# A change to a kernel

A Trainium2 kernel in raw Bass. Each change is traced through the code before it is run; then its result is given, and at the end why.

## The inputs

From the reference program:

~~~python
D_MODEL = 1024
BATCH = 1
SEQ = 1024
DEPTH = 1
DEC_BATCH = 8
DEC_SEQ = 1
PAST_LEN = 8192
PAGE_SIZE = 128
D_MIX = D_MODEL
ATTN_WIDTH = D_MIX // 2
S5_WIDTH = D_MIX - ATTN_WIDTH
HEAD_DIM = 64
V_DIM = 2 * HEAD_DIM
N_HEADS = ATTN_WIDTH // V_DIM
ROT_DIM = HEAD_DIM // 4
ROPE_THETA = 500000.0
Q_BLOCK = 128
S5_GROUP = 16
S5_GROUPS = S5_WIDTH // S5_GROUP
S5_STATE = 64
N_GROUPS_MOE = 4
EXP_PER_GROUP = 8
N_EXPERTS = N_GROUPS_MOE * EXP_PER_GROUP
TOP_K_IN_GROUP = 2
D_EXPERT = D_MODEL // 4
PROJ_COLS = 2 * N_HEADS * HEAD_DIM * 2 + N_HEADS * V_DIM + S5_WIDTH
EPS = 1e-5
NEG_INF = -1e30
kernel_name = "hymba_diffattn_s5_hmoe_step"
~~~

The reference program's inputs, by name, type and shape:

~~~text
x_prompt: float32 [1, 1024, 1024]
x_sample: float32 [8, 1, 1024]
cache_k: float32 [1, 640, 128, 8, 64]
cache_v: float32 [1, 640, 128, 4, 128]
state_s5_re: float32 [1, 8, 32, 64]
state_s5_im: float32 [1, 8, 32, 64]
page_table: int32 [8, 64]
ln1_g: float32 [1, 1024]
w_in: float32 [1, 1024, 2048]
lambda_q1: float32 [1, 64]
lambda_k1: float32 [1, 64]
lambda_q2: float32 [1, 64]
lambda_k2: float32 [1, 64]
subln_g: float32 [1, 128]
s5_a_re: float32 [1, 32, 64]
s5_a_im: float32 [1, 32, 64]
s5_log_dt: float32 [1, 32]
s5_b_re: float32 [1, 32, 64, 16]
s5_b_im: float32 [1, 32, 64, 16]
s5_c_re: float32 [1, 32, 16, 64]
s5_c_im: float32 [1, 32, 16, 64]
s5_d: float32 [1, 512]
w_glu: float32 [1, 512, 512]
b_glu: float32 [1, 512]
w_out: float32 [1, 1024, 1024]
ln2_g: float32 [1, 1024]
w_router_group: float32 [1, 1024, 4]
b_router_group: float32 [1, 4]
w_router_expert: float32 [1, 4, 1024, 8]
b_router_expert: float32 [1, 4, 8]
w_gate: float32 [1, 32, 1024, 256]
w_up: float32 [1, 32, 1024, 256]
w_down: float32 [1, 32, 256, 1024]
ln_f_g: float32 [1024]
~~~

## The kernel

This version passes the check below. Parts that the changes do not touch are left out, as marked.

~~~python
import numpy as np
import concourse.bass as bass
from concourse import mybir
from contextlib import ExitStack
SEQ, NB, D = 1024, 8, 1024
TT = SEQ + NB
KD = D // 128
NT = SEQ // 128
H, HD, VD = 4, 64, 128
QKW = 2 * H * HD
PROJ = 4 * QKW
NPAGE, PG = 64, 128
POOL = NB * NPAGE * 5 // 4
RING = 16
GRP = 8
TURNS = NPAGE // RING
SPP = 4
NPASS = NB // SPP
UPB = NPAGE // GRP
# ... lines 20 to 46 left out
QP = 4
PARTS = GRP // QP
def psum_keys(unit):
    k, a = unit[0], unit[1:]
    first = len(a) > 1 and a[-1] == 0
    return {
        "stats": [(("ss",), 2)], "dqkv": [(("dp",), 1)], "dprep": [(("rep",), 2), (("dqt",), 1)],
        "u": [(("u",) + a[:2], 1)] if first else [],
        "k": [(("k",) + a[:1], 1)] if first else [], "kt": [(("kT",) + a, 1)],
        "v": [(("v",) + a[:1], 1)] if first else [],
        "q": [(("q",) + a[:1], 1)] if first else [], "qt": [(("qT",) + a, 1)],
# ... lines 58 to 63 left out
        "out": [(("o",) + a[:2], 1)] if first or a == (NT,) else [],
# ... lines 65 to 68 left out
def streams():
    dec = []
    for x in range(NPASS):
        for t in range(TURNS):
            for g in range(2):
                for y in range(SPP):
                    dec.append((("K", x, t, g, y), 1.95, [(("ov", SPP * x - 1), 0.8)] if x else []))
        dec += [(("m1", x), 0.8, [(dec[-1][0], 0.9)]), (("m2", x), 0.3, [(("m1", x), 3.3)]),
                (("m3", x), 0.3, [(("m2", x), 1.0)]), (("pt", x), 2.3, [(("m3", x), 3.2)])]
        for y in range(SPP):
            b = SPP * x + y
            for t in range(TURNS):
# ... lines 81 to 85 left out
            dec.append((("ov", b), 0.4, [(("V", x, y, TURNS - 1, 1), 1.5)]))
# ... lines 87 to 90 left out
    half = 3.56
    proj = []
    for n in range(4):
        for a in range(2):
            proj += [(("u", n, a, f), half, []) for f in range(2)]
    for i in range(NT):
        proj += [(("k", i, f), half, []) for f in range(2)]
        if i:
            proj.append((("kt", i - 1), 0.6, [(("k", i - 1, 1), 3.5)]))
    proj.append((("v", 0, 0), half, []))
    proj.append((("kt", NT - 1), 0.6, [(("k", NT - 1, 1), 3.5)]))
    proj.append((("v", 0, 1), half, []))
    for i in range(1, NT):
        proj += [(("v", i, f), half, []) for f in range(2)]
    qs = []
    for i in range(NT):
        x = [(("qt", i - 2), 1.5)] if i >= 2 else [(("v", NT - 1, 1), 0)]
        qs += [(("q", i, 0), half, x), (("q", i, 1), half, [])]
    qt = [(("qt", i), 0.6, [(("q", i, 1), 3.5)] + ([(("S", i - 1, H - 1), 0)] if i else [])) for i in range(NT)]
    S, C, T, O = [], [], [], []
    heads = [(i, h) for i in range(NT) for h in range(H)]
    for n, (i, h) in enumerate(heads):
# ... lines 113 to 135 left out
    for n in range(4):
        late += [(("glu", n, a), half, [(("ld1",), 14.0)]) for a in range(2)]
# ... lines 138 to 140 left out
    for i in range(NT):
        x = [(("ld3",), 9.0), (("glu", 4, 0), 2.5), (("ot", NT - 1), 1.0)]
        late += [(("out", i, a, f), half, x) for a in range(2) for f in range(2)]
# ... lines 144 to 151 left out
def hold(unit):
    k, w = unit[0], 0.128 * (unit[1] + 1) if len(unit) > 1 else 0
    return {"S": 3.0 + 3.0 * w, "T": 0.5 + 0.8 * w, "O": 0.5, "pt": 1.3, "bY": 5.0, "bP": 1.5, "bK": 1.6,
            "bX": 0.8, "q": 0.8, "k": 0.8, "v": 0.8, "hT": 1.5, "out": 1.0}.get(k, 1.0)
def make_plan():
# ... lines 157 to 162 left out
    def place(unit):
        p, spots = nxt, []
        for key, n in psum_keys(unit):
# ... lines 166 to 170 left out
    while True:
        heads = []
        for rank, k in enumerate(lists):
            if at[k] < len(lists[k]):
                unit, cost, after = lists[k][at[k]]
                if all(x in end for x, _ in after):
                    ready = max([end[x] + lag for x, lag in after] + [0.0])
                    if unit[0] in "KV":
                        ready = max(ready, land[len(gone)] + 0.3, due)
                    ready = max([ready] + [free[b] for p, n in place(unit)[1] for b in range(p, p + n)])
# ... lines 181 to 185 left out
        unit, cost, _ = lists[k][at[k]]
        at[k] += 1
        t = max(t, ready) + cost
        end[unit] = t
        nxt, spots = place(unit)
        for p, n in spots:
            for b in range(p, p + n):
                free[b] = t + hold(unit)
                later = ("bG",) + unit[1:] if unit[0] == "bY" else unit[:-1] + (1,) if unit[0] in HALVES and len(unit) > 2 else None
# ... lines 195 to 197 left out
        for b in kept.get(unit, []):
            free[b] = t + 1.0
        if unit[0] in "KV":
# ... lines 201 to 204 left out
        plan.append(unit)
    return plan
def banks(plan):
    spot, held, count, p = {}, [None] * BANKS, [0] * BANKS, 0
    for unit in plan:
        for key, n in psum_keys(unit):
# ... lines 211 to 218 left out
def hymba_step(nc, io):
# ... lines 220 to 222 left out
    PLAN = [u + x for u in make_plan() for x in ([(p,) for p in range(PARTS)] if u[0] in ("K", "V") else [()])]
    SPOT, USES = banks(PLAN)
    POW = {}
    for unit in PLAN:
        if unit[0] in ("stats", "dout", "hn") or (unit[0] == "O" and unit[2] == H - 1):
            POW[unit] = len(POW)
    ctx = ExitStack()
    with ctx:
        def sb(name, shape, dt=f32):
            return ctx.enter_context(nc.sbuf_tensor(name, shape, dt))
        def sem(name):
            return ctx.enter_context(nc.semaphore(name))
# ... lines 235 to 243 left out
        ring = sb("ring", [128, RING, 512])
        dv = sb("dv", [NB, QKW])
        qpad = sb("qpad", [128, H, NB, 32])
        knT = sb("knT", [128, H, NB])
        sall = sb("sall", [128, TURNS, 512])
# ... lines 249 to 251 left out
        wmap = sb("wmap", [128, SPP + 1, H])
# ... lines 253 to 325 left out
        R = [region(b, SEQ, "p (t n) -> p t n", t=NT) for b in (21504, 22528)]
# ... lines 327 to 329 left out
        xmf, ringf = xm[:, :, :].rearrange("p k n -> p (k n)"), ring[:, :, :].rearrange("p a n -> p (a n)")
        WX = [region(21504, 6144), ringf[:, 0:6144], region(9216, 6144), xmf[:, 0:6144]]
        Wgu = [w[:, 0:4096].rearrange("p (k n) -> p k n", k=KD) for w in WX]
        Wdn = [w[:, 4096:6144].rearrange("p (k n) -> p k n", k=2) for w in WX]
        hg = [qpad[:, :, :, :].rearrange("p h b n -> p (h b n)"), ringf[:, 6144:7168]]
        hgT = [x.rearrange("p (k n) -> p k n", k=KD) for x in (region(28280, 1024), xmf[:, 6144:7168])]
        yb = [region(15360 + 1024 * s, 1024) for s in range(2)]
        tg, he, heT_ = ([region(17408 + 512 * a + 256 * s, 256) for s in range(2)] for a in range(3))
        lnf = region(19456, D)
        yg = [[w[:, 2048 * s + 1024 * c:2048 * s + 1024 * c + 1024] for c in range(2)]
              for w in (WX[2], WX[0], WX[3]) for s in range(3)]
        SC = ctx.enter_context(nc.psum_tensor("SC", [128, 512], f32))
        OD = ctx.enter_context(nc.psum_tensor("OD", [128, 512], f32))
        nkP, mxT, mbP, lP, aP = OD[0:32, 0:NB], OD[0:1, 128:256], OD[:, 256:257], OD[:, 257:258], OD[:, 260:264]
        WA = ctx.enter_context(nc.psum_tensor("WA", [128, 512 * BANKS], f32))
        W = [WA[:, 1024 * i:1024 * i + 1024] for i in range(3)]
        ps_full = [sem(f"ps_full{i}") for i in range(BANKS)]
        ps_free = [sem(f"ps_free{i}") for i in range(BANKS)]
        s_cst, s_lamv, s_lam = sem("s_cst"), sem("s_lamv"), sem("s_lam")
        s_wk = [sem(f"s_wk{k}") for k in range(KD)]
        s_xk = [sem(f"s_xk{k}") for k in range(KD)]
        s_pg = [sem(f"s_pg{k}") for k in range(RING // QP)]
        s_pgfree = sem("s_pgfree")
        s_tab = sem("s_tab")
        s_sq, s_sqread, s_xg, s_rstd, s_rep = sem("s_sq"), sem("s_sqread"), sem("s_xg"), sem("s_rstd"), sem("s_rep")
        s_dq, s_drope, s_dst, s_qbd = sem("s_dq"), sem("s_drope"), sem("s_dst"), sem("s_qbd")
        s_u = sem("s_u")
        s_k, s_q, s_v, s_kr, s_qr, s_kT, s_qT = (sem(x) for x in (
            "s_k", "s_q", "s_v", "s_kr", "s_qr", "s_kT", "s_qT"))
        s_kst = [sem(f"s_kst{n}") for n in range(2)]
        s_vst = sem("s_vst")
        s_mx, s_exp, s_comb, s_ATs, s_att = sem("s_mx"), sem("s_exp"), sem("s_comb"), sem("s_ATs"), sem("s_att")
        s_ms, s_rs = sem("s_ms"), sem("s_rs")
        s_mix = sem("s_mix")
        s_score, s_evac, s_nk, s_m1, s_mT, s_mrep, s_mb, s_nb, s_pexp = (sem(x) for x in (
            "s_score", "s_evac", "s_nk", "s_m1", "s_mT", "s_mrep", "s_mb", "s_nb", "s_pexp"))
        s_l, s_lP, s_ptw, s_pv, s_o4, s_aP, s_ad, s_ad2, s_dmix = (sem(x) for x in (
            "s_l", "s_lP", "s_ptw", "s_pv", "s_o4", "s_aP", "s_ad", "s_ad2", "s_dmix"))
        s_ust = [sem(f"s_ust{n}") for n in range(2)]
        s_dve5, s_act5, s_ld5, s_uz, s_u5, s_Td, s_h0, s_dk = (sem(x) for x in (
            "s_dve5", "s_act5", "s_ld5", "s_uz", "s_u5", "s_Td", "s_h0", "s_dk"))
        s_pA, s_pB, s_pt5, s_ks, s_Xs, s_scan, s_sqy, s_gx, s_g5, s_y5, s_yst = (sem(x) for x in (
            "s_pA", "s_pB", "s_pt5", "s_ks", "s_Xs", "s_scan", "s_sqy", "s_gx", "s_g5", "s_y5", "s_yst"))
        s_zt, s_mix2, s_wl, s_wo, s_x1 = (sem(x) for x in ("s_zt", "s_mix2", "s_wl", "s_wo", "s_x1"))
        s_xo, s_sq2, s_h2, s_h2T = (sem(x) for x in (
            "s_xo", "s_sq2", "s_h2", "s_h2T"))
        s_hst = [sem(f"s_hst{n}") for n in range(2)]
        s_fx = sem("s_fx")
        s_rexp, s_rex2, s_oh, s_lst, s_route = (sem(x) for x in ("s_rexp", "s_rex2", "s_oh", "s_lst", "s_route"))
        m_w = [sem(f"m_w{n}") for n in range(4)]
        m_hg = [sem(f"m_hg{n}") for n in range(2)]
        m_st = [sem(f"m_st{n}") for n in range(2)]
        m_sd = [sem(f"m_sd{n}") for n in range(2)]
        m_T, m_hT, m_gu, m_th, m_he, m_heT, m_heS, m_y, m_ys = (sem(x) for x in (
            "m_T", "m_hT", "m_gu", "m_th", "m_he", "m_heT", "m_heS", "m_y", "m_ys"))
        s_stored = sem("s_stored")
        s_row, s_col = sem("s_row"), sem("s_col")
        f_g = s_xk + [sem("f_gd")]
        f_gf, f_x, f_sq, f_ms, f_rs, f_out, f_st = (sem(x) for x in (
            "f_gf", "f_x", "f_sq", "f_ms", "f_rs", "f_out", "f_st"))
        def slot(*key):
            p, n = SPOT[key][0:2]
            return WA[:, 512 * p:512 * p + 512 * n]
        def filled(*key):
            return ps_full[SPOT[key][0]], SPOT[key][2]
        def full_sem(*key):
            return ps_full[SPOT[key][0]]
        def free_sem(*key):
            return ps_free[SPOT[key][0]]
        def vacant(eng, *key):
            for p, count in SPOT[key][3]:
                eng.wait_ge(ps_free[p], count)
        def ytile(y):
            return tqv[:, y, :, :]
        def ypsum(n, y):
            return slot("Y", n, y).rearrange("p (e c) -> p e c", e=2)[:, :, 0:2 * (NC + NB)]
        block = ctx.enter_context(nc.Block())
        @block.sync
        def _(sp):
            sp.dma_start(ptab[:, :], io["page_table"]).then_inc(s_tab, 16)
            for k in range(KD):
                sp.dma_start(xm[:, k, :], io["xT"][k, :, :]).then_inc(s_xk[k], 16)
                for n, w in enumerate((w_q, w_k, w_v, w_u)):
# ... lines 413 to 437 stand in the diff
            sp.wait_ge(s_route, 1)
            weights(slice(0, 1), 0)
            sp.wait_ge(s_pgfree, RING // QP + NB * 2 * NPAGE // QP)
            weights(slice(1, 2), 1)
            sp.wait_ge(*filled("o", NT))
            weights(slice(2, 3), 2)
            weights(slice(3, 4), 3)
            n4 = sp.value_load(plan_t[0:1, MAXT:MAXT + 1], min_val=NE // 4, max_val=MAXT // 4)
            with sp.Fori(1, n4) as q:
                for v in range(4):
                    e = sp.value_load(plan_t[0:1, bass.ds(4 * q + v, 1)], min_val=0, max_val=NE - 1)
                    sp.wait_ge(m_y, 4 * q + (v - 3))
                    weights(bass.ds(e, 1), v)
            sp.wait_ge(s_stored, 1)
            for i in range(NT):
                for c in range(2):
                    sp.dma_start(yg[i][c], io["y_scratch"][SEQ * c + 128 * i:SEQ * c + 128 * i + 128, :]).then_inc(f_g[i], 16)
            for i in range(NT + 1):
                sp.wait_ge(f_out, i + 1)
                if i < NT:
                    sp.dma_start(io["y_p"][i, :, :], x1[:, i, :]).then_inc(f_st, 16)
                else:
                    sp.dma_start(io["y_s"], x1[0:NB, NT, :]).then_inc(f_st, 16)
            sp.wait_ge(f_st, 16 * (NT + 1))
        @block.gpsimd
        def _(gp):
            gp.dma_start(consts[:, :], io["consts"]).then_inc(s_cst, 16)
            gp.dma_start(colw[:, :], io["colw"]).then_inc(s_cst, 16)
            gp.dma_start(rope[:, :, :], io["rope"]).then_inc(s_cst, 16)
            gp.dma_start(br[:, :], io["b_r"].partition_broadcast(128)).then_inc(s_cst, 16)
            gp.dma_start(wr[:, :, :], io["w_r"]).then_inc(s_cst, 16)
            gp.dma_start(bglu[:, :], io["b_glu"]).then_inc(s_cst, 16)
            gp.dma_start(lamv[:, :, :], io["lamv"].partition_broadcast(128)).then_inc(s_lamv, 16)
            gp.dma_start(par, io["s5_par"]).then_inc(s_ld5, 16)
            gp.dma_start(bc, io["s5_bc"]).then_inc(s_ld5, 16)
            def stats():
                gp.memset(qpad[:, :, :, :], 0.0).then_inc(s_qbd, 1)
                gp.wait_ge(s_cst, 96)
                root(rstd[:, :], ("stats",))
            def root(x, key):
                gp.wait_ge(s_ms, POW[key] + 1)
                gp.tensor_tensor(x, x, consts[0:x.shape[0], C_NH:C_NH + 1].to_broadcast(list(x.shape)), ALU.pow).then_inc(s_rs, 1)
            def O(i, h):
                if h == H - 1:
                    root(st[:, 24:28], ("O", i, h))
            def dout():
                root(st[0:32, 30:31], ("dout",))
            def dqkv():
                gp.wait_ge(s_drope, 1)
                gp.dma_start(io["v_s"], dv[:, :]).then_inc(s_dst, 16)
                gp.dma_start(io["k_s"], qk[0:NB, QKW:2 * QKW]).then_inc(s_dst, 16)
            def dprep():
                gp.wait_ge(*filled("dqt"))
                gp.memset(U[:, :, 0:NB], 0.0)
                gp.memset(U[:, :, NB + NC:UC], 0.0)
                gp.drain().then_inc(s_uz, 1)
                gp.wait_ge(s_qbd, 2)
                gp.dma_start(io["us_scratch"].rearrange("n p b -> p n b"), usT).then_inc(s_dst, 16)
            def u(n, a, f):
                if a == 1 and f == 1:
                    gp.wait_ge(s_u, 2 * n + 2)
                    gp.dma_start(io["u_scratch"][n, :, :, :], ustage[n % 2]).then_inc(s_ust[n % 2], 16)
                    if n == 3:
                        gp.memset(T5, 0.0).then_inc(s_uz, 1)
            def k(i, f):
                if f == 1:
                    gp.wait_ge(s_kr, i + 1)
                    gp.dma_start(io["k_p"][i, :, :], kbuf[i % 2]).then_inc(s_kst[i % 2], 16)
            def v(i, f):
                if f == 1:
                    gp.wait_ge(s_v, i + 1)
                    gp.dma_start(io["v_p"][i, :, :], V[:, i, :]).then_inc(s_vst, 16)
            def bU(n):
                if n:
                    gp.wait_ge(*filled("Y", n - 1, 1))
                else:
                    gp.wait_ge(s_dst, 48)
                    gp.wait_ge(s_uz, 2)
                gp.wait_ge(s_ust[n % 2], 16 * (n // 2 + 1))
                src = io["u_scratch"][n, :, :, :].rearrange("(g h) s c -> h g s c", h=W5)
# ... lines 518 to 572 left out
            def gather(q, v):
                gp.indirect_dma_start(hg[v % 2][0:CAP, :], None, io["h2_scratch"],
                                      bass.IndirectOffsetOnAxis(ap=idc[0:CAP, v:v + 1], axis=0))\
                    .then_inc(m_hg[v % 2], 16)
            def scatter(q, v):
                gp.wait_ge(m_ys, 4 * q + (v + 1))
                gp.dma_start(io["y_dec"][bass.ds(4 * NB * q + NB * v, NB), :], yb[v % 2][CAP:128, :]).then_inc(m_sd[v % 2], 16)
                gp.indirect_dma_start(io["y_scratch"], bass.IndirectOffsetOnAxis(ap=idc[0:CAP, 4 + v:5 + v], axis=0),
# ... lines 581 to 589 left out
            for unit in PLAN:
                if unit[0] in todo:
                    todo[unit[0]](*unit[1:])
            gp.wait_ge(s_pgfree, RING // QP + NB * 2 * NPAGE // QP)
# ... lines 594 to 608 left out
            for c in range(2):
                gp.indirect_dma_start(yg[NT][c][0:NB, :], None, io["y_dec"][0:NE * NB, :],
                                      bass.IndirectOffsetOnAxis(ap=rows[0:NB, c:c + 1], axis=0)).then_inc(f_g[NT], 16)
# ... lines 612 to 625 left out
        def _(act):
# ... lines 627 to 632 left out
            def dqkv():
                act.wait_ge(*filled("dp"))
                for n, out in enumerate((qk[0:NB, 0:QKW], qk[0:NB, QKW:2 * QKW], dv[:, :], du)):
# ... lines 636 to 697 left out
                    act.drain().then_inc(free_sem("S", i, h, c), 1)
# ... lines 699 to 711 left out
            def K(x, t, g, y, p):
                if y < SPP - 1 or p < PARTS - 1:
                    return
                if t == 0 and g == 0 and x:
                    act.wait_ge(s_pv, SPP * x)
                act.wait_ge(s_score, 2 * (TURNS * x + t) + g + 1)
                act.activation(sall[:, t, 256 * g:256 * g + 256], (SC, OD)[g][:, 0:256],
# ... lines 719 to 798 left out
            for unit in PLAN:
                if unit[0] in todo:
                    todo[unit[0]](*unit[1:])
# ... lines 802 to 805 left out
            def turned(q, v):
                act.wait_ge(m_heT, 4 * q + (v + 1))
                act.activation(heT_[v % 2], (SC, OD)[v % 2][:, 0:256], ACT.Copy, scale=0.5).then_inc(m_heS, 1)
            def store(q, v, first=False):
                act.wait_ge(m_y, 4 * q + (v + 1))
                if not (first and v < 2):
# ... lines 812 to 814 left out
            def step(q, v, first=False, last=False):
# ... lines 816 to 818 left out
                store(q, v, first)
# ... lines 820 to 823 left out
            for v in range(4):
                step(0, v, first=True)
# ... lines 826 to 841 left out
        def _(dve):
# ... lines 843 to 877 left out
            def stats():
# ... lines 879 to 885 left out
                dve.tensor_copy(sumrow[:, SEQ:TT], SC[0:1, 0:NB])
# ... lines 887 to 889 left out
                dve.scalar_tensor_tensor(wmap[:, 0:SPP, :].rearrange("p y h -> p (y h)"), consts[:, C_M1:C_M1 + SPP * H],
                                         lamt[:, 7:8], consts[:, C_M0:C_M0 + SPP * H], MUL, ADD)
                dve.drain()
                dve.wait_ge(s_col, 1)
                mean_sq(rstd[:, 0:NT], OD[:, 0:NT], D)
                mean_sq(rstd[0:NB, NT:NT + 1], OD[0:NB, NT:NT + 1], D)
# ... lines 896 to 913 left out
            def dprep():
# ... lines 915 to 917 left out
                for h in range(H):
                    for c in range(2):
                        for y in range(SPP):
                            dve.tensor_copy(qpad[64 * c:64 * c + 64, h, y::SPP, 8 * y + 2 * h + c],
                                            src[64 * c:64 * c + 64, 0, h, y::SPP])
# ... lines 923 to 993 left out
            def m1(x):
# ... lines 995 to 1000 left out
                dve.wait_ge(s_evac, 2 * TURNS * (x + 1))
# ... lines 1002 to 1021 left out
            def ov(b):
                x, y = divmod(b, SPP)
# ... lines 1024 to 1028 left out
                dve.tensor_copy(o4s[:, :], SC[:, :])
                dve.tensor_scalar(wmap[:, SPP, :], wmap[:, y, :], mrow[:, 4:5], None, MUL)
# ... lines 1031 to 1329 left out
            def pick_b(lo, hi):
# ... lines 1331 to 1337 left out
                for c, hot in enumerate((hot1, hot2)):
# ... lines 1339 to 1473 left out
            for unit in PLAN:
                if unit[0] in todo:
                    todo[unit[0]](*unit[1:])
            def silu(q, v, more=True):
                gu = W[2][:, 512 * (v % 2):512 * (v % 2) + 512]
                if more:
                    dve.tensor_copy(idc[:, v:v + 1], ids[:, bass.ds(4 * q + (v + 4), 1)])
                dve.wait_ge(m_th, 4 * q + (v + 1))
                dve.tensor_copy(idc[:, 4 + v:5 + v], dst[:, bass.ds(4 * q + v, 1)])
# ... lines 1483 to 1536 left out
        def _(pe):
            def mm(out, lhsT, rhs, first=True, last=True, **kw):
                return pe.matmul(out, lhsT, rhs, start=first, stop=last, **kw)
            def stats():
                pe.nop().then_inc(s_pgfree, RING // QP)
                pe.wait_ge(s_cst, 96)
                for k in range(KD):
                    pe.wait_ge(s_sq, k + 1)
                    for out, c0, c1 in ((slot("ss")[:, 0:512], 0, 512), (slot("ss")[:, 512:SEQ], 512, SEQ),
                                        (SC[:, 0:NB], SEQ, TT)):
                        last = mm(out, ones, sq[:, k % 2, c0:c1], k == 0, k == KD - 1)
# ... lines 1548 to 1551 left out
                for t in range(NT + 1):
                    cols = sumrow[:, 128 * t:128 * t + 128] if t < NT else sumrow[:, SEQ:TT]
                    last = mm(OD[0:(NB if t == NT else 128), t:t + 1], cols, ones[0:1, 0:1], True, True,
                              skip_group_check=True)
                last.then_inc(s_col, 1)
            def dqkv():
                pe.wait_ge(s_xg, KD)
                vacant(pe, "dp")
                for k in range(KD):
                    pe.wait_ge(s_wk[k], 64)
                    for n, w in enumerate((w_q, w_k, w_v, w_u)):
                        last = mm(slot("dp")[32 * n:32 * n + NB, 0:512], xm[:, k, SEQ:TT], w[:, k, :], k == 0, k == KD - 1)
                last.then_inc(full_sem("dp"), 1)
            def dprep():
                pe.wait_ge(s_rep, 1)
                vacant(pe, "rep")
                for i in range(NT):
                    last = mm(slot("rep")[:, 128 * i:128 * i + 128], ones, diag[:, i, :])
# ... lines 1570 to 1572 left out
                for j in range(3 * H):
                    src = qk[0:NB, 128 * j:128 * j + 128] if j < 2 * H else du[:, 128 * (j - 2 * H):128 * (j - 2 * H) + 128]
                    last = pe.transpose(slot("dqt")[:, NB * j:NB * j + NB], src, ident[0:NB, 0:NB])
                last.then_inc(full_sem("dqt"), 1)
            def u(n, a, f):
                if f == 0:
                    vacant(pe, "u", n, a)
                for k in range(4 * f, 4 * f + 4):
                    last = mm(slot("u", n, a)[:, :], w_u[:, k, 128 * n:128 * n + 128], xm[:, k, 512 * a:512 * a + 512],
                              k == 0, k == KD - 1)
                if f == 1:
                    last.then_inc(full_sem("u", n, a), 1)
            def product(key, w, i, f):
                if f == 0:
                    vacant(pe, key, i)
                for k in range(4 * f, 4 * f + 4):
                    last = mm(slot(key, i)[:, :], xm[:, k, 128 * i:128 * i + 128], w[:, k, :], k == 0, k == KD - 1)
                if f == 1:
                    last.then_inc(full_sem(key, i), 1)
            def k_(i, f):
                product("k", w_k, i, f)
            def v(i, f):
                product("v", w_v, i, f)
            def q(i, f):
                product("q", w_q, i, f)
            def kt(i):
                pe.wait_ge(s_kr, i + 1)
                vacant(pe, "kT", i)
                for j in range(H):
                    last = pe.transpose(slot("kT", i)[:, 128 * j:128 * j + 128], kbuf[i % 2][:, 128 * j:128 * j + 128], ident)
                last.then_inc(full_sem("kT", i), 1)
            def qt(i):
                pe.wait_ge(s_qr, i + 1)
                vacant(pe, "qT", i)
                for j in range(H):
                    last = pe.transpose(slot("qT", i)[:, 128 * j:128 * j + 128], kbuf[i % 2][:, 128 * j:128 * j + 128], ident)
                last.then_inc(full_sem("qT", i), 1)
            def S(i, h):
                w = 128 * (i + 1)
                pe.wait_ge(s_qT, i + 1)
                pe.wait_ge(s_kT, i + 1)
                for c in range(2):
                    vacant(pe, "S", i, h, c)
                    for a in range(0, w, 512):
                        b = min(w, a + 512)
                        last = mm(slot("S", i, h, c)[:, a:b], qT[64 * c:64 * c + 64, h, :],
                                  kT[64 * c:64 * c + 64, h, a:b])
                    last.then_inc(full_sem("S", i, h, c), 1)
            def T(i, h):
                n = H * i + h
                pe.wait_ge(s_comb, n + 1)
                vacant(pe, "AT", i, h)
                for j in range(i + 1):
                    last = pe.transpose(slot("AT", i, h)[:, 128 * j:128 * j + 128],
                                        P[:, n % 2, 0, 128 * j:128 * j + 128], ident)
                last.then_inc(full_sem("AT", i, h), 1)
            def O(i, h):
                n = H * i + h
                vacant(pe, "O", i, h)
                pe.wait_ge(s_ATs, n + 1)
                pe.wait_ge(s_v, i + 1)
                for j in range(i + 1):
                    last = mm(slot("O", i, h)[:, 0:VD], P[:, n % 2, 1, 128 * j:128 * j + 128],
                              V[:, j, VD * h:VD * h + VD], j == 0, j == i)
                last.then_inc(full_sem("O", i, h), 1)
            def ot(i):
                pe.wait_ge(s_att, i + 1)
                vacant(pe, "oT", i)
                for h in range(H):
                    last = pe.transpose(slot("oT", i)[:, 128 * h:128 * h + 128], att[:, 128 * h:128 * h + 128], ident)
                last.then_inc(full_sem("oT", i), 1)
            def landed(x, unit, half, p):
                pe.wait_ge(s_pg[PARTS * half + p], 16 * QP * (SPP * UPB * x + unit // 2 + 1))
            def K(x, t, g, y, p):
                if t + g + y + p == 0:
                    pe.wait_ge(s_qbd, 2)
                    pe.wait_ge(s_rstd, 1)
                    if x:
                        pe.wait_ge(s_ad, SPP * x)
                landed(x, 2 * SPP * t + SPP * g + y, y % 2, p)
# ... lines 1653 to 1661 stand in the diff
                    return
                last.then_inc(s_score, 1)
                pe.wait_ge(s_score, 2 * (TURNS * x + t) + g + 1)
                pe.nop().then_inc(s_pgfree, 1)
            def m1(x):
                pe.wait_ge(s_evac, 2 * TURNS * (x + 1))
                for y in range(SPP):
                    for h in range(H):
                        last = mm(nkP, qpad[:, h, SPP * x + y, :], knT[:, h, :], h + y == 0, h == H - 1 and y == SPP - 1)
                last.then_inc(s_nk, 1)
            def m2(x):
                pe.wait_ge(s_m1, x + 1)
                pe.transpose(mxT, mrow[:, 0:1], ident).then_inc(s_mT, 1)
            def m3(x):
                pe.wait_ge(s_mrep, x + 1)
                mm(mbP, mrep[:, :, :].rearrange("a j e -> a (j e)"), ones[0:1, 0:1]).then_inc(s_mb, 1)
            def pt(x):
                pe.wait_ge(s_pexp, x + 1)
                for n in range(4):
                    vacant(pe, "PT", x, n)
                    for j in range(4):
                        last = pe.transpose(slot("PT", x, n)[:, 128 * j:128 * j + 128],
                                            sall[:, n, 128 * j:128 * j + 128], ident)
                    last.then_inc(full_sem("PT", x, n), 1)
                vacant(pe, "PTn", x)
                pe.transpose(slot("PTn", x)[0:NB, 0:128], snew[:, :], ident).then_inc(full_sem("PTn", x), 1)
                pe.wait_ge(s_l, x + 1)
                mm(lP, consts[:, C_SUM:C_SUM + 128], mrow[:, 2:3]).then_inc(s_lP, 1)
            def Vv(x, y, r, g, p):
                if r + g + p == 0:
                    if y:
                        pe.wait_ge(s_o4, SPP * x + y)
                    else:
                        pe.wait_ge(s_ptw, x + 1)
                landed(x, SPP * UPB + UPB * y + 2 * r + g, g, p)
                for j in range(QP * p, QP * p + QP):
                    t, q, c = j // 2, j % 2, j % 4
                    blk = sall[:, r, 256 * g + 128 * q:256 * g + 128 * q + 128]
                    last = mm(SC[32 * c:32 * c + 32, :], blk[:, 32 * t:32 * t + 32], ring[:, GRP * g + j, :],
                              r == 0 and g == 0 and j < 4, r == TURNS - 1 and g == 1 and j >= 4 and c > 0,
                              skip_group_check=True)
                last.then_inc(s_pgfree, 1)
                if r == TURNS - 1 and g == 1 and p == PARTS - 1:
                    mm(SC[0:32, :], ptn[:, 0:32], dv[:, :], False, True, skip_group_check=True).then_inc(s_pv, 1)
            def ov(b):
                pe.wait_ge(s_o4, b + 1)
                for h in range(H):
                    last = mm(aP[:, h:h + 1], o4s[:, 128 * h:128 * h + 128], wmap[:, SPP, h:h + 1])
                last.then_inc(s_aP, 1)
            def dout():
                pe.wait_ge(s_ad2, 1)
                vacant(pe, "dss")
                mm(slot("dss")[0:32, 0:1], aD2[:, :, :].rearrange("p h b -> p (h b)"), ones[:, 0:1])\
                    .then_inc(full_sem("dss"), 1)
            def dout2():
                pe.wait_ge(s_ad2, 2)
                vacant(pe, "drep")
                mm(slot("drep")[:, 0:H * NB], ones[0:32, :], dg32).then_inc(full_sem("drep"), 1)
            def bP(n):
                pe.wait_ge(s_pA, n + 1)
                vacant(pe, "pt", n)
                for q in range(8):
                    m, j = divmod(q, JQ)
                    last = pe.transpose(slot("pt", n)[:, 128 * q:128 * q + 128],
                                        PB[:, m, j, :, :].rearrange("p r h -> p (r h)"), ident)
                last.then_inc(full_sem("pt", n), 1)
            def bK(n):
                pe.wait_ge(s_pB, n + 1)
                vacant(pe, "kk", n)
                for j in range(JQ):
                    for e in range(2):
                        p = slice(64 * e, 64 * e + 64)
                        c = 512 * e + 128 * j
                        for m, C in enumerate((CLr, CLn)):
                            last = mm(slot("kk", n)[:, c:c + 128], Bt[p, m, j, :, :].rearrange("p s h -> p (s h)"),
                                      C[p, j, 0:CH, :].rearrange("p s h -> p (s h)"), m == 0, m == 1)
                last.then_inc(full_sem("kk", n), 1)
            def bX(n, j):
                pe.wait_ge(s_u5, 16 * (CH + 3) * (n + 1))
                pe.wait_ge(s_pt5, n + 1)
                vacant(pe, "X", n, j)
                w = NC + NB
                for m in range(2):
                    for e in range(2):
                        last = mm(slot("X", n, j)[64 * e:64 * e + 64, w * m:w * m + w], PT5[:, m, j, 64 * e:64 * e + 64],
                                  U[:, 4 * e + j, NB:UC], skip_group_check=True)
                last.then_inc(full_sem("X", n, j), 1)
            def bY(n, y):
                pe.wait_ge(s_scan, n + 1)
                pe.wait_ge(s_uz, n + 3)
                pe.wait_ge(s_Td, 16 * CH * (n + 1))
                vacant(pe, "Y", n, y)
                w = NC + NB
                for l in range(2):
                    for e in range(2):
                        j = 2 * y + l
                        g = 4 * e + j
                        p = slice(64 * e, 64 * e + 64)
                        o = slot("Y", n, y)[:, 512 * e + w * l:512 * e + w * l + w]
                        mm(o, T5[:, g, :], U[:, g, 0:w], True, False, skip_group_check=True)
                        mm(o, CLr[p, j, 1:CH + 1, :].rearrange("p s h -> p (s h)"), Hs[p, 0, j, 0:w], False, False,
                           skip_group_check=True)
                        last = mm(o, CLn[p, j, 1:CH + 1, :].rearrange("p s h -> p (s h)"), Hs[p, 1, j, 0:w], False, True,
                                  skip_group_check=True)
                last.then_inc(full_sem("Y", n, y), 1)
            def glu(n, a):
                pe.wait_ge(s_wl, 16 * (2 * NQ + 1))
                vacant(pe, "z", n, a)
                if n < 4:
                    for k in range(4):
                        last = mm(slot("z", n, a)[:, :], wglu[:, k, 128 * n:128 * n + 128],
                                  yT[:, k, 512 * a:512 * a + 512], k == 0, k == 3)
                else:
                    for m in range(4):
                        for k in range(4):
                            last = mm(slot("z", n, a)[:, NB * m:NB * m + NB], wglu[:, k, 128 * m:128 * m + 128],
                                      yT[:, k, SEQ:TT], k == 0, k == 3)
                last.then_inc(full_sem("z", n, a), 1)
            def out_(i, a=0, f=0):
                if f == 0:
                    pe.wait_ge(s_wo, 32)
                    pe.wait_ge(s_mix, NT)
                    pe.wait_ge(s_mix2, 9)
                if i == NT:
                    pe.wait_ge(s_dmix, 1)
                    vacant(pe, "o", i)
                    for k in range(KD):
                        for c in range(4):
                            last = mm(slot("o", i)[32 * c:32 * c + NB, 0:256], xm[:, k, SEQ:TT],
# ... lines 1791 to 1795 left out
                for k in range(4 * f, 4 * f + 4):
                    last = mm(slot("o", i, a)[:, :], xm[:, k, 128 * i:128 * i + 128],
# ... lines 1798 to 1808 left out
            def r_(i):
# ... lines 1810 to 1812 left out
                for k in range(KD):
                    x = h2T[:, i % 2, k, :] if i < NT else hgT[0][:, k, CAP:128]
                    last = mm(slot("r", i)[0:r, 0:36], x, wr[:, k, :], k == 0, k == KD - 1)
                last.then_inc(full_sem("r", i), 1)
            def rank_():
# ... lines 1818 to 1820 left out
                mm(rank, consts[:, C_UP:C_UP + 128], OHs.rearrange("p t e -> p (t e)"), True, False,
                   skip_group_check=True)
                for i in range(NT):
                    n = NT - i
                    last = mm(rank[:, 32 * (i + 1):288], ones, OHs[:, i:i + 1, :].to_broadcast([128, n, NE]),
                              False, i == NT - 1, skip_group_check=True)
                last.then_inc(full_sem("rank"), 1)
            def ids_():
                pe.wait_ge(s_lst, 2)
                vacant(pe, "ids")
                for c in range(2):
                    for i in range(NT):
                        last = mm(slot("ids")[:, 0:MAXT], R[c][:, i, :], TO[c][:, i, :], c + i == 0,
# ... lines 1834 to 1856 left out
            for unit in PLAN:
                if unit[0] in todo:
                    todo[unit[0]](*unit[1:])
            def gate_up(q, v):
                pe.wait_ge(m_w[v % 4], 32 * q + 32 * (v // 4 + 1))
                pe.wait_ge(m_hT, 4 * q + (v + 1))
                for k in range(KD):
                    last = mm(W[2][:, 512 * (v % 2):512 * (v % 2) + 512], hgT[v % 2][:, k, :], Wgu[v % 4][:, k, :],
                              k == 0, k == KD - 1)
                last.then_inc(m_gu, 1)
            def turn_he(q, v):
                pe.wait_ge(m_he, 4 * q + (v + 1))
                for k in range(2):
                    last = pe.transpose((SC, OD)[v % 2][:, 128 * k:128 * k + 128], he[v % 2][:, 128 * k:128 * k + 128],
                                        ident)
                last.then_inc(m_heT, 1)
            def down(q, v, first=False):
                pe.wait_ge(m_heS, 4 * q + (v + 1))
                if not (first and v == 0):
                    pe.wait_ge(m_ys, 4 * q + v)
                for a in range(2):
                    for k in range(2):
                        last = mm(W[1][:, 512 * a:512 * a + 512], heT_[v % 2][:, 128 * k:128 * k + 128],
                                  Wdn[v % 4][:, k, 512 * a:512 * a + 512], k == 0, k == 1)
                last.then_inc(m_y, 1)
            def step(q, v, first=False, last=False):
# ... lines 1883 to 1887 left out
                if first and v == 0:
                    settled(2, 3)
                down(q, v, first)
# ... lines 1891 to 1897 left out
            for v in range(4):
                step(0, v, first=True)
# ... lines 1900 to 1904 left out
def constants():
# ... lines 1906 to 1912 left out
    for x in range(NPASS):
        c[:, C_NEG + NB * x:C_NEG + NB * x + NB] = np.where(SPP * x + p[:, None] % 32 // 8 == np.arange(NB), 0.0, NEG)
    for y in range(SPP):
# ... lines 1916 to 1996 left out
~~~

## The check

Each version is built for the chip and then run in the instruction-level simulator with its race detector on. The run must end, and the outputs must be finite and agree with the reference within bounds. A version can fail by a data race, a semaphore race, a deadlock, NaN or inf, wrong values, a read of memory that it has not written, or a refusal by the build. The simulator fills memory that was never written with NaN and refuses most reads of bytes that still belong to an earlier tile. The race detector takes semaphore waits and drains, with what follows from them, as order. Queue order serves between TensorE's matmuls and transposes, except in the row-tile case below; on another engine it does not order a compute instruction's write after an earlier compute instruction's read, whatever the distance. It also counts as data races, when nothing orders them, two engines on one PSUM bank and 32-partition quadrant, reads included; two matmuls from different row tiles of one tiling mode into one bank and quadrant; and two Pool instructions in which different Q7 cores both read or both write the same 16 partitions, the cores being counted from each operand's start partition. A wait on an engine's compute instruction covers its earlier compute instructions. Most reads of SBUF or PSUM bytes last written under another tensor's name are refused, padding included.

## Change 1, to the kernel above

~~~diff
--- before.py
+++ after.py
@@ -413,25 +413,25 @@
                     sp.dma_start(w[:, k, :], io["w_in"][n, k, :, :]).then_inc(s_wk[k], 16)
             sp.wait_ge(s_tab, 16)
             page_regs = [ctx.enter_context(sp.register(f"page{j}")) for j in range(GRP)]
-            def eight(cache, first, unit, half):
+            def eight(cache, first, unit, half, order):
                 sp.load(page_regs, ptab[0:1, bass.ds(first, GRP)])
                 pages = [sp.snap(x, min_val=0, max_val=POOL - 1) for x in page_regs]
-                for j, page in enumerate(pages):
-                    if j % QP == 0:
-                        sp.wait_ge(s_pgfree, unit * PARTS + (j // QP + 1))
-                    sp.dma_start(ring[:, GRP * half + j, :], cache[bass.ds(page, 1), :, :]
-                                 .rearrange("a p n -> p (a n)")).then_inc(s_pg[PARTS * half + j // QP], 16)
+                for n, j in enumerate(order):
+                    if n % QP == 0:
+                        sp.wait_ge(s_pgfree, unit * PARTS + (n // QP + 1))
+                    sp.dma_start(ring[:, GRP * half + j, :], cache[bass.ds(pages[j], 1), :, :]
+                                 .rearrange("a p n -> p (a n)")).then_inc(s_pg[PARTS * half + n // QP], 16)
             with sp.Fori(0, NPASS) as x:
                 with sp.Fori(0, TURNS) as t:
                     for g in range(2):
                         for y in range(SPP):
                             eight(io["cacheK"], x * (SPP * NPAGE) + t * RING + (NPAGE * y + GRP * g),
-                                  x * (2 * SPP * UPB) + t * (2 * SPP) + (SPP * g + y), y % 2)
+                                  x * (2 * SPP * UPB) + t * (2 * SPP) + (SPP * g + y), y % 2, (0, 2, 4, 6, 1, 3, 5, 7))
                 with sp.Fori(0, SPP) as y:
                     with sp.Fori(0, TURNS) as t:
                         for g in range(2):
                             eight(io["cacheV"], x * (SPP * NPAGE) + y * NPAGE + t * RING + GRP * g,
-                                  x * (2 * SPP * UPB) + y * UPB + t * 2 + (SPP * UPB + g), g)
+                                  x * (2 * SPP * UPB) + y * UPB + t * 2 + (SPP * UPB + g), g, range(GRP))
             def weights(e, v):
                 sp.dma_start(Wgu[v], io["w_gu"][e, :, :, :].rearrange("a p k n -> p (a k) n")).then_inc(m_w[v], 16)
                 sp.dma_start(Wdn[v], io["w_dn"][e, :, :, :].rearrange("a p k n -> p (a k) n")).then_inc(m_w[v], 16)
@@ -1653,9 +1653,9 @@
                 if t and y + p == 0:
                     pe.wait_ge(s_evac, 2 * (TURNS * x + t) + g - 1)
                 for h in range(H):
-                    for c in range(2 * p, 2 * p + 2):
-                        last = mm((SC, OD)[g][32 * c:32 * c + 32, 0:256], qpad[:, h, SPP * x + y, :],
-                                  ring[:, GRP * (y % 2) + 2 * c:GRP * (y % 2) + 2 * c + 2, 128 * h:128 * h + 128],
+                    for c in range(4):
+                        last = mm((SC, OD)[g][32 * c:32 * c + 32, 128 * p:128 * p + 128], qpad[:, h, SPP * x + y, :],
+                                  ring[:, GRP * (y % 2) + 2 * c + p, 128 * h:128 * h + 128],
                                   h + y == 0, h == H - 1 and y == SPP - 1, skip_group_check=True)
                 if y < SPP - 1 or p < PARTS - 1:
                     last.then_inc(s_pgfree, 1)
~~~

### Trace

1. The diff, in order.
- `eight(..., order)`: the page DMAs of one unit follow `order`. The counter `n` picks the part, and `j` picks the ring slot and page register. It touches `ring`, `s_pgfree`, `s_pg[0..3]`.
- K calls pass `(0, 2, 4, 6, 1, 3, 5, 7)`, so part 0 is the even slots and part 1 the odd slots.
- V calls pass `range(GRP)`, so part 0 is slots 0..3 and part 1 slots 4..7.
- PE `K`: each part now visits all four quadrants c. It writes `[32 * c:32 * c + 32, 128 * p:128 * p + 128]` of SC or OD, from slot `2 * c + p`, with the same start expression `h + y == 0`.

2. Page data against matmul operand, K only. Is each slot landed before it is read? For unit 0, half 0, the DMAs n=0..3 fill slots 0, 2, 4, 6 and each adds 16 to `s_pg[0]`; n=4..7 fill 1, 3, 5, 7 on `s_pg[1]`. PE at p=0 waits `s_pg[0] >= 16*4*1 = 64` and reads `2*c+0` = 0, 2, 4, 6. At p=1 it waits `s_pg[1] >= 64` and reads 1, 3, 5, 7. Page `pages[j]` still goes to slot j. Middle trip, unit 13 (t=1, g=1, y=1, half 1): the wait is `64 * (6 + 1) = 448` on `s_pg[2 + p]`, the seventh filling. Closed by `landed`.

3. Semaphore counts. `s_pgfree` begins at `RING // QP = 4`, and each consumed part adds 1. Part p of unit u waits for `2u + p + 1`, so 2u+p-3 parts must have been consumed: parts 0 through 2(u-2)+p. That releases exactly part p of unit u-2, the previous user of the same half. `s_pg[k]` takes four increments of 16 per filling, and the next filling starts only after PE has passed its wait on the previous one, through `s_pgfree`. The totals per pass are unchanged, so no deadlock and no semaphore race follows from the counts.

4. Slot reuse inside K. Unit 2 part 0 waits for `s_pgfree >= 5`: unit 0 part 0 is consumed, that is slots 0, 2, 4, 6, the same four slots about to be written. Part 1 waits for 6 and writes 1, 3, 5, 7, which unit 0 part 1 released. Inside V both sides use 0..3 and 4..7. Both steady states close.

5. Slot reuse where K hands over to V. Does "part 0 of u-2 released" still name the same slots? Pass x=0 has K units 0..31 and V units from `SPP * UPB = 32`. The last K units are t=3, g=1: unit 30 is y=2, half 0, and unit 31 is y=3, half 1. V unit 32 is y=0, t=0, g=0, half 0.
- SP at unit 32, n=0: `sp.wait_ge(s_pgfree, 32*2 + 1)` = 65. That means 61 consumed parts, indices 0..60. Index 60 is unit 30 part 0, slots 0, 2, 4, 6.
- SP then issues DMAs into slots 0, 1, 2, 3.
- Slots 1 and 3 are read by `K(0, 3, 1, 2, 1)`, part index 61, whose `last.then_inc(s_pgfree, 1)` makes the count 66. The wait for 66 comes only at n=4, after the writes to slots 1 and 3 have been issued.

6. Could anything else order those accesses? SP executes no other wait between the `s_tab` wait and the end of these loops in the printed lines. The part-0 increment to 65 comes from PE before it runs `landed` for part 61, so PE's history at 65 covers neither the part-61 matmuls nor the landing of unit 30's part-1 DMAs. Therefore the V DMA into slot 1 is unordered with the TensorE read of slot 1 (a write after a read). It is also unordered with unit 30's own DMA into slot 1, which signals `s_pg[1]`, never waited on by SP. The Trainium skill's DMA page says two DMAs on the same engine or queue are not ordered in their writes and that a completion semaphore is needed. Queue order does not rescue it. This is a data race on `ring`.

7. Other hand-overs. V unit 33 (half 1) writes slots 8..11 after unit 31 part 0 (8, 10, 12, 14) is released: slots 9 and 11 have the same fault. V to K: unit 64 (x=1) part 0 writes 0, 2, 4, 6 after 129, meaning unit 62 part 0 (slots 0..3) is released, while slots 4 and 6 are still owned by unit 62 part 1. The mixture therefore repeats at each boundary.

8. PSUM access order in `K`. p=0 now writes quadrants 2 and 3 as well. Is the evacuation of the previous turn awaited first? At t>0, y=p=0, the wait is `s_evac >= 2 * (TURNS * x + t) + g - 1`. For t=1, g=0 that is 1, the evacuation of SC at turn 0; for g=1 it is 2, that of OD. It precedes every quadrant's write, so no ACT conflict arises. All K matmuls contract over 128 partitions, so there are no differing row tiles. At t=0 the waits `s_qbd`, `s_rstd` and, for x=1, `s_ad` come before p=0, which is the first writer. Closed.

9. Written bits. At y=0, p=0, h=0 the matmul starts with `True` and writes columns 0:128 of quadrant c; h=1..3 accumulate. Then y=0, p=1, h=0 also has `h + y == 0`, so it starts again in the same bank and quadrant. The PSUM page of the Trainium skill says this flag clears the bits of the whole 2 KiB bank over that quadrant. Columns 0:128 keep their data, with bits clear. At y=1, p=0, h=0 start is false and the bits of 0:128 are clear, so it overwrites. The stationary `qpad[:, h, 1, :]` is nonzero only at columns `8*y + 2*h + c`, that is 8 and 9 for h=0, so rows 0..7 of each quadrant, the y=0 scores, become 0. Every even page of sequences 0 and 4 loses its scores. `skip_group_check=True` sets the group check aside, so the loss surfaces as finite wrong attention.

10. Operand legality and layout. `ring[:, slot, 128h:128h+128]` is [128, 128] with partitions in dim 0; the output is 32 by 128 fp32 inside one bank. Page 2c+p still lands at columns 128p of quadrant c, so the `sall` layout that `activation(sall[:, t, 256 * g...], ...[:, 0:256]` writes is unchanged, and all 256 columns are written.

11. Weighing. Two faults stand on every schedule. The unordered ring accesses at K unit 30 part 1 against V unit 32 part 0 are met while the run is going, under a race detector. The erased y=0 scores start earlier in the run but only show when outputs are compared at the end. The forecast is a data race first, with wrong values behind it.

Verdict before the run: it fails with a data race (chance of passing: 2 in 100).

### Result

The version failed with a data race.

~~~text
RaceCondition: Single-core race (core 0)
WRITE(ring) without proper synchronization with prior op READ(ring) which is PE instruction #1370, but this WRITE is only synchronized with PE instructions through #1369. The current op is SDMA packets on HWDGE queue of SP (qSPDynamicHW) engines 0,1,2,3,4,5,6,7,8,9,10,11,12,13,14,15 (#298 on engine 0).
Prior Instruction I-6915 :  PE Matmult wait:S[s_pg1]>=1024 out=[dt.float32@OD_set+128:[[512, 32], [1, 128]]] in=[dt.float32@ring_set+512:[[8192, 128], [1, 128]], dt.float32@qpad_set+64:[[1024, 128], [1, 32]]] start_tensor_calc=False stop_tensor_calc=False tile_size=(128, 32) tile_position=(0, 0) 
Current Instruction I-765 :  SP DMACopy out=[dt.float32@ring_set+512:[[8192, 128], [1, 512]], R64[SP_bcreg0_lo:SP_bcreg0_hi]] in=[dt.float32@in_cacheV_set:R[SP_tmp_763][[512, 128], [1, 512]], R64[SP_bcreg0_lo:SP_bcreg0_hi]] queue=qSPDynamicHW mode=Copy oob_is_err=True cce_op=AluOpType.bypass single_packet=False ant_dge_precooked=True  update:S[s_pg0]+=16
~~~

## Trying a fix

Steps 5 to 7 found it. Instruction #1370 waits `s_pg1` >= 1024 = 16 * 4 * 16 (unit 30), and `ring_set+512` is slot 1; SP, covered through #1369, writes it from `cacheV`, updating `s_pg0`. V needs K's even and odd parts, on SP and PE. Step 9's start flag is mended too.

~~~diff
--- before.py
+++ after.py
@@ -432,5 +432,5 @@
                         for g in range(2):
                             eight(io["cacheV"], x * (SPP * NPAGE) + y * NPAGE + t * RING + GRP * g,
-                                  x * (2 * SPP * UPB) + y * UPB + t * 2 + (SPP * UPB + g), g, range(GRP))
+                                  x * (2 * SPP * UPB) + y * UPB + t * 2 + (SPP * UPB + g), g, (0, 2, 4, 6, 1, 3, 5, 7))
             def weights(e, v):
                 sp.dma_start(Wgu[v], io["w_gu"][e, :, :, :].rearrange("a p k n -> p (a k) n")).then_inc(m_w[v], 16)
@@ -1657,5 +1657,5 @@
                         last = mm((SC, OD)[g][32 * c:32 * c + 32, 128 * p:128 * p + 128], qpad[:, h, SPP * x + y, :],
                                   ring[:, GRP * (y % 2) + 2 * c + p, 128 * h:128 * h + 128],
-                                  h + y == 0, h == H - 1 and y == SPP - 1, skip_group_check=True)
+                                  h + y + p == 0, h == H - 1 and y == SPP - 1, skip_group_check=True)
                 if y < SPP - 1 or p < PARTS - 1:
                     last.then_inc(s_pgfree, 1)
@@ -1695,5 +1695,5 @@
                         pe.wait_ge(s_ptw, x + 1)
                 landed(x, SPP * UPB + UPB * y + 2 * r + g, g, p)
-                for j in range(QP * p, QP * p + QP):
+                for j in range(p, GRP, PARTS):
                     t, q, c = j // 2, j % 2, j % 4
                     blk = sall[:, r, 256 * g + 128 * q:256 * g + 128 * q + 128]
~~~

Part p now names the same four slots in every unit, so each `s_pgfree` count releases exactly what SP writes, at both hand-overs; counts stay equal. In `Vv` each quadrant still meets its j < 4 page first, so its start flags hold. In `K` the single start per quadrant clears the bank's bits, and part 1 then overwrites its clear columns. The remaining risk is a left-out line that relies on the old part order, which looks small. Chance of passing: 91 in 100.

The patched version passed the check.

The run confirms that the three patched lines together pass; it tested none alone, and the patched version was not run on a chip. The patch cures the fault. `Vv` takes its parts as even and odd slots too, so the wait counts stay as they were. It keeps the change's regrouping of K and gives up the 0 to 7 load order of V's pages. The printed lines show no further place to mend.

## Why change 1 failed

The deciding rule is that a wait covers only the parts it counts. It comes from the code and the message: `s_pgfree` counts parts, not slots, so with these wait counts a hand-over frees the right slots only if K and V divide a ring half alike; a wait there that also counted the part holding the other slots would order them too. Before the change both used slots 0..3 and then 4..7.

On a chip nothing holds the V page back either, and the DMA page says two DMAs on one queue are not ordered in their writes. How often the timing would hit was not run.

The trace in hindsight. The forecast of a data race was right, and step 5 decided it, with step 6 ruling out any other order. The recounts hold: 448 in step 2, 5 in step 4, 66 in step 5, 129 in step 7. Step 8 rests on the `s_evac` increments, which are left out.

The second fault, in step 9, follows from the PSUM page's rule on start flags. The failing run stopped before showing it, and no run had it alone. The patched version lacks it, since `h + y + p == 0` starts each quadrant once in a turn's scores. The failing run names one hand-over only; the other boundaries of step 7 rest on the same arithmetic.

To carry over. When a change regroups which ring slots one credit stands for, check every phase that shares the ring, and run the wait arithmetic across the hand-over between phases, slot by slot.
